# A change to a kernel

A Trainium2 kernel in raw Bass. Each change is traced through the code before it is run; then its result is given, and at the end why.

## The inputs

From the reference program:

~~~python
D_MODEL = 1024
BATCH = 1
SEQ = 512
DEPTH = 1
HG_HEADS = 4
HG_KDIM = 128
HG_VDIM = 128
HG_KWIDTH = HG_HEADS * HG_KDIM
HG_WIDTH = HG_HEADS * HG_VDIM
DA_HEADS = 4
DA_HEAD_DIM = 64
DA_WIDTH = DA_HEADS * 2 * DA_HEAD_DIM
MIX_WIDTH = HG_WIDTH + DA_WIDTH
IN_SIZES = (HG_KWIDTH, HG_KWIDTH, HG_WIDTH, HG_WIDTH, DA_WIDTH, DA_WIDTH, DA_WIDTH)
IN_WIDTH = sum(IN_SIZES)
D_FF = -(-8 * D_MODEL // (3 * 256)) * 256
CHUNK = 64
Q_BLOCK = 128
EPS = 1e-6
N_MOD = 6
HEAD_DIM = 64
NSA_HEADS = 8
NSA_KV_GROUPS = 2
NSA_REP = NSA_HEADS // NSA_KV_GROUPS
SB_HEADS = 8
CMP_BLOCK = 32
CMP_STRIDE = 16
CMP_HIDDEN = 2 * HEAD_DIM
SEL_BLOCK = 64
SEL_TOPK = 8
WINDOW = 512
SEL_Q_CHUNK = 64
D_FF_2 = -(-8 * D_MODEL // (3 * 256)) * 256
RMS_EPS = 1e-6
NEG_INF = -1e30
FORCE_PRIORITY = 1e4
ATTN_SCALE = 1.0 / math.sqrt(HEAD_DIM)
NSA_Q_DIM = NSA_HEADS * HEAD_DIM
NSA_KV_DIM = 6 * NSA_KV_GROUPS * HEAD_DIM
NSA_GATE_DIM = 3 * NSA_HEADS
SB_QKV_DIM = 3 * SB_HEADS * HEAD_DIM
def setup_inputs(seed=0):
    out = dict(first_inputs(seed))
    for name, value in second_inputs(seed + 1).items():
        if name != "x":
            out[name + "_2"] = value
    return out
def setup_inputs(seed=0):
    import zlib
    import numpy as np
    out = dict(_drawn_inputs(seed))
    spreads = {}
    factors = {'b_ada': 4.121,
     'norm1_w': 7.383,
     'hgrn_gnorm_w': 8.0,
     'diff_lambda_q1': 4.001,
     'diff_lambda_k1': 64.0,
     'diff_lambda_q2': 64.0,
     'diff_subln_w': 64.0,
     'norm2_w': 8.0,
     'cmp_pos_k_2': 200.0,
     'cmp_pos_v_2': 23.843,
     'diff_lambda_k2': 8.0}
    for name, (base, spread) in spreads.items():
        noise = np.random.default_rng([zlib.crc32(name.encode()), seed]).standard_normal(out[name].shape)
        drawn = base * np.exp(spread * noise) if base else spread * noise
        out[name] = __import__('jax').numpy.asarray(drawn.astype(out[name].dtype))
    for name, factor in factors.items():
        out[name] = (out[name] * factor).astype(out[name].dtype)
    return out
~~~

## The kernel

This version passes the check below. Parts that the changes do not touch are left out, as marked.

~~~python
import itertools
from contextlib import ExitStack
import concourse.bass as bass
from concourse import mybir
F32 = mybir.dt.float32
F32R = mybir.dt.float32r
I32 = mybir.dt.int32
ALU = mybir.AluOpType
ACT = mybir.ActivationFunctionType
AX_X = mybir.AxisListType.X
ds = bass.ds
P = 128
# ... lines 13 to 58 left out
def build(nc, t_in, out):
    PH, UNITS = plan()
    ctx = ExitStack()
    with ctx:
        base = 1280
        here = [base]
        def at(name, shape, dt=F32, where=None):
# ... lines 66 to 68 left out
            off = here[0] if where is None else where
            if where is None:
# ... lines 71 to 232 left out
        sb_m, sb_s, sb_r = sem("sb_m"), sem("sb_s"), sem("sb_r")
        a_z, a_b, a_m, a_e = sem("a_z"), sem("a_b"), sem("a_m"), sem("a_e")
        a_w, a_t, a_wt, a_pv = sem("a_w"), sem("a_t"), sem("a_wt"), sem("a_pv")
        pair_ok, mh_ok, ml_ok = sem("pair_ok"), sem("mh_ok"), sem("ml_ok")
        c_in, c_h, c_hb, c_hx, c_hg = (sem("c_in"), sem("c_h"), sem("c_hb"), sem("c_hx"), sem("c_hg"))
        c_kv, c_kvc, c_pos, c_ct = sem("c_kv"), sem("c_kvc"), sem("c_pos"), sem("c_ct")
        c_z, c_v, c_e, c_t, c_wt = sem("c_z"), sem("c_v"), sem("c_e"), sem("c_t"), sem("c_wt")
        v2_turn, v2_turned = sem("v2_turn"), sem("v2_turned")
        y_f, y_h, y_l = sem("y_f"), sem("y_h"), sem("y_l")
        o_n, o_t, o_c, stored = sem("o_n"), sem("o_t"), sem("o_c"), sem("stored")
        o_last, o_row_a, o_row_v = sem("o_last"), sem("o_row_a"), sem("o_row_v")
        block = ctx.enter_context(nc.Block())
        W = {n: t_in[n] for n in ("w_in", "w_out", "w_ffn_gate", "w_ffn_up", "w_ffn_down", "w_in_2", "w_proj_a_2",
                                  "w_proj_b_2", "w_out_2", "w_ffn_gate_2", "w_ffn_up_2", "w_ffn_down_2")}
        ADA = [t_in[n] for n in ("w_ada", "w_ada_2")]
        DOWN = [(0, 8), (8, 16), (16, 22)]
        def unit_source(name, i, c, snap):
            def tile(w, n, a=0, b=KT):
                if isinstance(n, int):
                    return w[n, :, a * P:b * P], b - a
                return w[bass.ds(snap(n), 1), :, a * P:b * P].rearrange("o p x -> (o p) x"), b - a
            if name in TILES:
                return tile(W["w_in"], TILES[name][i * PH[name].units + c])
            if name in ("out1a", "out1"):
                half = 0 if name == "out1a" else NT
                return tile(W["w_out"], c, half, half + NT)
            if name == "out2":
                return tile(W["w_out_2"], i * 2 + c)
            if name == "ff1":
                return tile(W[("w_ffn_gate", "w_ffn_up")[c]], i)
            if name == "ff2":
                return tile(W[("w_ffn_gate_2", "w_ffn_up_2")[c]], c if isinstance(i, int) and i == 0 else i + 1)
            if name == "x3":
                return tile(W[("w_ffn_up_2", "w_ffn_gate_2")[c]], c)
            if name in ("down1", "down2"):
                return tile(W["w_ffn_down" if name == "down1" else "w_ffn_down_2"], i * 2 + c // 3, *DOWN[c % 3])
            if name in ("qf2", "qg2", "qa2"):
                return tile(W["w_in_2"], ("qf2", "qg2", "qa2").index(name) + c)
            if name in ("x2", "kv2"):
                return tile(W["w_in_2"], 4 + (c if name == "x2" else KV_PARTS[c]))
            if name == "b2":
                return tile(W["w_in_2"], i * 2 + (11 + c))
            i0 = 4 if name == "mergeB" else 0
            if name != "mergeA" and c < 2:
                return tile(W["w_in_2"], i + (23 + 8 * c + i0))
            return tile(W[("w_proj_a_2", "w_proj_b_2")[c % 2]], i + i0, 0, 4)
        KV_PARTS = (6, 2, 4, 3, 5)
        NSA_TILES, ATT_TILES = 24, 36
        PARTS = ((0, 1), (2,), (3,))
        B2_UNITS, GATE_UNITS = 12, 8
        PORTIONS = [12] * ATT_TILES + [24] * 2
        FILL = {}
        for m_, n_ in enumerate(PORTIONS):
            done_ = sum(PORTIONS[:m_])
            FILL[m_] = (done_ // 24, done_ % 24, done_ % 24 + n_)
        def work(m):
            if m < NSA_TILES:
                return m // 6, (m // 3) % 2, PARTS[m % 3]
# ... lines 291 to 296 stand in the diff
        def closes(m):
            if not 0 <= m < ATT_TILES:
                return None
            pair, br, _ = work(m)
            return pair if m % 3 == 2 and br != 0 else None
        MOD_AFTER = {PH["a1"].u0 + n + 1: [MOD0 - 1 + n] for n in range(1, 13)}
        MOD_AHEAD = {PH["da1"].u0: [32]}
        MOD_STATES = {PH["da1"].u0 + 1: [33, 34]}
        for n_ in range(2):
            MOD_AFTER[PH["da1"].u0 + 2 * n_ + 1] = [35 + n_]
        for n_ in range(3):
            MOD_AFTER[PH["out1"].u0 + n_ + 1] = [37 + n_]
        for n_ in range(22):
            MOD_AFTER[PH["ff1"].u0 + 2 * n_ + 2] = [40 + 2 * n_, 41 + 2 * n_]
        MOD_AFTER[PH["down1"].u0 + 2] = [84, 85]
        for n_ in range(1, 11):
            MOD_AFTER[PH["down1"].u0 + 2 * n_ + 2] = [85 + n_]
        TILES = {"in1": [4, 0, 5, 6, 7, 8, 1, 9], "a1": [2, 10, 3, 11, 16, 20, 12, 13, 14, 15, 24, 17, 21, 25],
                 "da1": [18, 22, 26, 19, 23, 27]}
        DRAINED = {}
        for name_ in TILES:
            for n_, tile_ in enumerate(TILES[name_]):
                DRAINED[tile_] = PH[name_].a0 + n_ + 1
        A1_UNITS, STEPS, SLOTS = len(TILES["a1"]), 8 * HEADS1, 4 * HEADS1 + 4
        SLOT_END = [KT + (A1_UNITS - 1) * KT * (p + 1) // SLOTS for p in range(SLOTS)]
        def done_in(n):
            return sum(end < KT * (n + 1) for end in SLOT_END) if n else -1
        DRAIN_AT = {done_in(n) + 1: n for n in range(A1_UNITS)}
        SPLIT_IN, SPLIT_AT = {}, {0: 1}
        for n_ in range(2, A1_UNITS):
            t_ = done_in(n_ - 1)
            early = 2 * KT * n_ <= (SLOT_END[t_ - 1] if t_ else KT) + SLOT_END[t_]
            (SPLIT_IN if early else SPLIT_AT)[t_ if early else t_ + 1] = n_
        STEP_OF = [(2 * (p // 16) + p % 2, (p % 16) // 2) for p in range(STEPS)]
        GROWN = [sum(1 if s_ == 0 else 2 for _, s_ in STEP_OF[:p + 1]) for p in range(STEPS)]
        MERGED = [p + 1 + sum(1 for _, s_ in STEP_OF[:p + 1] if s_ == 7) for p in range(STEPS)]
        LAST_STEP = [p for h_ in range(HEADS1) for p in range(STEPS) if STEP_OF[p] == (h_, 7)]
        PACKED = [sum(1 for _, s_ in STEP_OF[:p + 1] if s_ < 7) for p in range(STEPS)]
        TURN_V, TURN_K = {1: 0, 2: 1, 13: 2, 14: 3}, {8: 0, 10: 1, 16: 2, 18: 3}
        SUM_U, HEAD_O = {9: 0, 11: 1, 17: 2, 19: 3}, {11: 0, 12: 1, 18: 2, 20: 3}
        VALUES_TURNED, KEYS_TURNED = (1, 2, 5, 6), (3, 4, 7, 8)
        DA_TILES_N = 3 * HEADS1
        V_AT = {3 * h + 2: h for h in range(HEADS1)}
        HG_AT = {3: 0, 4: 1, 6: 2, 7: 3}
        DA_FILL = {}
        for m_, (name_, n_, a_, b_) in enumerate(
                [("da1", n, a, a + 12) for n in range(3) for a in (0, 12)] + [("da1", 3, 0, 24), ("da1", 4, 0, 24)]
                + [("da1", 5, 0, 12), ("da1", 5, 12, 24), ("out1a", 0, 0, 12), ("out1a", 1, 0, 6),
                   ("out1a", 1, 6, 12), ("out1a", 2, 0, 12)]):
            DA_FILL[m_] = (PH[name_], n_, a_, b_, 3 * (KT if name_ == "da1" else NT))
        DA_BEGUN = [m_ for m_ in DA_FILL if DA_FILL[m_][2] == 0]
        DA_ENDED = [m_ for m_ in DA_FILL if DA_FILL[m_][3] == DA_FILL[m_][4]]
        OUT1_BANKS = [B[n] for n in (0, 2, 3, 1, 4, 5, 6, 7)]
        def spare(m):
            return B[2 + (m + 1) % 2]
        def da_fill(m):
            return DA_FILL.get(m)
        def over(eng, name, body, peel=False, part=None):
# ... lines 355 to 550 left out
        def _(pe):
            def passes(bank, slot, nk, rh, rl, k0, first, last, tiles=None):
                for k in range(nk):
                    if tiles is not None:
# ... lines 555 to 617 left out
            def beside_units(k_norm, banks, ph, c):
                def pair(k):
                    pe.wait_ge(n_uh, KT * k_norm + k + 1)
                    for n in range(2):
                        for w in (xh, xl):
                            nc.tensor.matmul(banks[n][:], w[k_norm][n][:, k * P:(k + 1) * P], uh[:, k, :],
                                             start=(k == 0 and w is xh), stop=False)
# ... lines 625 to 882 left out
            def da_scores(m):
                h, part = divmod(m, 3)
                if m == 0:
                    pe.wait_ge(g_a, MERGED[STEPS - 1])
                if m >= 2:
                    pe.wait_ge(zb_ok, 2 * (m - 1))
                if part == 0:
                    pe.wait_ge(drain_a, max(DRAINED[16 + h], DRAINED[20 + h]))
                for i in PARTS[part]:
                    for ab in range(2):
                        half = slice(64 * ab, 64 * ab + 64)
                        mm = nc.tensor.matmul(B[4 + 2 * (m % 2) + ab][:, place(m, i)],
                                              p1[half, 16 + h, i * P:(i + 1) * P],
                                              p1[half, 20 + h, 0:ZLEN[i]], start=True, stop=True)
                mm.then_inc(z_ok, 1)
# ... lines 898 to 904 left out
                    pe.wait_ge(v_turned, V_AT[m + 1] + 1)
                if m + 1 in HG_AT:
                    pe.wait_ge(mx_f, HG_AT[m + 1] + 1)
                for j in range(span_of(m) // P):
                    mm = nc.tensor.transpose(B[2 + m % 2][:, j * P:(j + 1) * P],
                                             z1[2 * (m % 3) + 1][:, j * P:(j + 1) * P], ident[:])
                mm.then_inc(t_ok, 1)
            def da_output(m):
                h, part = divmod(m, 3)
                pe.wait_ge(wt_ok, m + 1)
                if part == 0:
                    pe.wait_ge(v_turned, h + 1)
                    if h:
                        pe.wait_ge(o_kept, h)
                    else:
                        pe.wait_ge(drain_a, PH["da1"].a0)
                for i, j in ((i, j) for i in PARTS[part] for j in range(i + 1)):
                    turned = slice(place(m, i).start + j * P, place(m, i).start + (j + 1) * P)
                    mm = nc.tensor.matmul(B[0][:, i * P:(i + 1) * P], wt1[m % 2][:, turned],
                                          vd1[:, h % 2, j * P:(j + 1) * P], start=(j == 0), stop=(j == i))
                mm.then_inc(pv_ok, 1)
            def turn_mix(bank, src):
                for j in range(NT):
                    mm = nc.tensor.transpose(bank[:, j * P:(j + 1) * P], src[:, j * P:(j + 1) * P], ident[:])
                mm.then_inc(mx_t, 1)
            def da_spare(m):
                if m in V_AT:
                    h = V_AT[m]
                    pe.wait_ge(drain_a, DRAINED[24 + h])
                    for j in range(NT):
                        mm = nc.tensor.transpose(spare(m)[:, j * P:(j + 1) * P], p1[:, 24 + h, j * P:(j + 1) * P],
                                                 ident[:])
                    mm.then_inc(v_turn, 1)
                if m in HG_AT:
                    pe.wait_ge(mx_n, HG_AT[m] + 1)
                    for n, c in enumerate(CHUNK_AT):
                        bank = spare(m)[:, n * P:(n + 1) * P]
                        mm = nc.tensor.transpose(bank if c < 2 else bank[:, ::-1],
                                                 p1[:, 8 + HG_AT[m], c * P:(c + 1) * P], ident[:])
                    mm.then_inc(mx_t, 1)
            def fill1(m, second):
                if da_fill(m) is None:
                    return
                ph, n, m0, m1, end = da_fill(m)
                if m0 == 0 and not second:
                    take(ph, 0, n)
                    if ph.name == "da1" or n == 0:
                        pe.wait_ge(drain_a, ph.a0 + n)
                    else:
                        pe.wait_ge(drain_v, ph.d0 + n)
                    if ph.name == "out1a" and n == 0:
                        pe.wait_ge(mx_l, HEADS1)
                slot, cut = (ph.u0 + n) % 2, m0 + (m1 - m0) // 3
                rh, rl = (uh, ul) if ph.name == "da1" else (mixh, mixl)
                for k, p in (divmod(x, 3) for x in (range(cut, m1) if second else range(m0, cut))):
                    mm = nc.tensor.matmul(B[1][:], (wl if p == 2 else wh)[:, slot, k * P:(k + 1) * P],
                                          (rl if p == 1 else rh)[:, k, :], start=(k == 0 and p == 0),
                                          stop=(3 * k + p == end - 1))
# ... lines 963 to 970 stand in the diff
                if 2 <= m < DA_TILES_N + 2:
                    da_turn(m - 2)
                fill1(m, False)
                fill1(m, True)
            def out1_first(t):
                ph = PH["out1a"]
                slot = take(ph, 0, t)
                if t == 3:
                    pe.wait_ge(drain_v, ph.d0 + 3)
                elif t == 4:
                    pe.wait_ge(zb_ok, 2 * DA_TILES_N)
                passes(B[1] if t == 3 else B[t], slot, NT, mixh, mixl, 0, True, False)
            def turn_da_mix(h):
                pe.wait_ge(mx_n, HEADS1 + h + 1)
                if h == 0:
                    pe.wait_ge(wt_ok, DA_TILES_N)
                elif h == 2:
                    pe.wait_ge(o_kept, HEADS1)
                elif h == 3:
                    pe.wait_ge(mx_f, HEADS1 + 1)
                turn_mix((B[2], B[3], B[0], B[2])[h], p1[:, 24 + h, :])
            out1_first(3)
            out1_first(4)
            out1_first(5)
            turn_da_mix(0)
            turn_da_mix(1)
            turn_da_mix(2)
            out1_first(6)
            turn_da_mix(3)
            out1_first(7)
            ph = PH["out1"]
            for t in range(KT):
                slot = take(ph, 0, t)
                if t < 3:
                    pe.wait_ge(mx_f, HEADS1 + (3, 4, 2)[t])
                passes(OUT1_BANKS[t], slot, NT, mixh, mixl, NT, t < 3, True, (mx_l, NT) if t == 0 else None)
            norm(1)
            keep_busy(2, B[2])
            spread(B[7], rcol, n_col, 1, n_rstd)
            keep_busy(5, B[2])
            ffn("ff1", H1)
            down("down1", 0)
            unscaled_unit(PH["qf2"], 2)
            beside_units(2, (B[0], B[1]), PH["qg2"], 0)
            spread(B[6], rcolr, r_col, 1, r_rstd)
            query_unit(0)
            pe.wait_ge(c_in, 64)
            pe.wait_ge(drain_a, PH["x2"].a0 + 2)
            for jj in range(16):
                for n in range(2):
                    mm = nc.tensor.matmul(B[4][64 * n:64 * n + CWIDE, 0:P],
                                          kds[:, n].rearrange("p g t -> p (g t)")[
                                              :, 2 * jj:2 * jj + CSTRIDE * (CWIDE - 1) + 1:CSTRIDE],
                                          w1c[:, n, jj, :], start=(jj == 0), stop=(jj == 15), skip_group_check=True)
            mm.then_inc(c_h, 1)
            pe.wait_ge(c_pos, 32)
            for n in range(2):
                nc.tensor.matmul(B[5][:, n:n + 1], wfin[:, n, :], ones[:, 0:1], start=(n == 0), stop=(n == 1),
# ... lines 1029 to 1085 left out
                for k, p in (divmod(x, 3) for x in (range(cut, m1) if second else range(m0, cut))):
                    mm = nc.tensor.matmul(B[1][:], (wl if p == 2 else wh)[:, slot, k * P:(k + 1) * P],
                                          (ul if p == 1 else uh)[:, k, :], start=(k == 0 and p == 0),
                                          stop=(k == KT - 1 and p == 2))
                if second and m1 == 3 * KT:
                    mm.then_inc(unit_done, 1)
            def pair_scores(m):
                pair, br, parts = work(m)
                if m >= NSA_TILES + 2:
                    pe.wait_ge(sb_s, 4 * (m - NSA_TILES - 1))
                elif m >= 2:
                    pe.wait_ge(a_b, 2 * (m - 1))
                for i in parts:
                    for ab in range(2):
                        half = slice(64 * ab, 64 * ab + 64)
                        if m < NSA_TILES:
                            q, k = qa[half, pair, :], kdup[half, br, pair // 2, :]
                        else:
                            q, k = qkvb[half, pair - 4, :], qkvb[half, pair, :]
                        mm = nc.tensor.matmul(B[4 + 2 * (m % 2) + ab][:, place(m, i)], q[:, i * P:(i + 1) * P],
                                              k[:, 0:ZLEN[i]], start=True, stop=True)
                mm.then_inc(a_z, 1)
            def pair_turn(m):
                if m:
                    pe.wait_ge(a_wt, 2 * m)
                for ab in range(2):
                    pe.wait_ge(a_w, 2 * m + ab + 1)
                    for j in range(span_of(m) // P):
                        mm = nc.tensor.transpose(B[2 + ab][:, j * P:(j + 1) * P],
                                                 zt[2 * (m % 3) + ab][:, j * P:(j + 1) * P], ident[:])
                    mm.then_inc(a_t, 1)
            def pair_output(m):
                pair, br, parts = work(m)
                first = m % 3 == 0 and br != 1
                if first and pair:
                    pe.wait_ge(ml_ok, pair)
                if first and br == 0:
                    for ab in range(2):
                        r = (2 * pair + ab) % REP
                        nc.tensor.matmul(B[0][64 * ab:64 * ab + 64, :], vc[CPAD * r:CPAD * (r + 1), pair // 2, :],
                                         wct[CPAD * r:CPAD * (r + 1), pair // 2, :], start=True, stop=False,
                                         skip_group_check=True)
                pe.wait_ge(a_wt, 2 * m + 2)
                for i, j in ((i, j) for i in parts for j in range(i + 1)):
                    turned = slice(place(m, i).start + j * P, place(m, i).start + (j + 1) * P)
                    for ab in range(2):
                        if br is not None:
                            v = vsw[:, br, j * P + HD * (pair // 2):j * P + HD * (pair // 2) + HD]
                        else:
                            v = vbt[:, pair - 4, j * P + HD * ab:j * P + HD * ab + HD]
                        mm = nc.tensor.matmul(B[0][64 * ab:64 * ab + 64, i * P:(i + 1) * P], v,
                                              wt2[2 * (m % 2) + ab][:, turned],
                                              start=(i == 0 and br is None),
                                              stop=(closes(m) is not None and j == i), skip_group_check=True)
                mm.then_inc(a_pv, 1)
            pe.wait_ge(c_v, 2)
            pe.wait_ge(drain_a, PH["kv2"].a0 + 4)
# ... lines 1143 to 1156 stand in the diff
                split_fill = m == 0 or m in (NSA_TILES + 1, NSA_TILES + 2)
                if split_fill:
                    fill(m, False)
                if m == 0:
                    pe.wait_ge(v2_turned, 3)
                    pe.wait_ge(c_e, 6)
                    for g_ in range(GROUPS):
                        for i in range(NT):
                            mm = nc.tensor.transpose(B[2 + g_][:, i * P:(i + 1) * P],
                                                     zc[:, i, g_ * REP:(g_ + 1) * REP, :].rearrange("p r n -> p (r n)"),
                                                     ident[:])
                    mm.then_inc(c_t, 1)
                if m == 2:
                    pe.wait_ge(c_wt, 1)
                if m in (NSA_TILES + 1, NSA_TILES + 2):
                    pe.wait_ge(v2_turned, 2 * (m - NSA_TILES) + 3)
                if 2 <= m < ATT_TILES + 2:
                    pair_turn(m - 2)
                if not split_fill:
                    fill(m, False)
                fill(m, True)
            ph = PH["mergeA"]
            for i in range(ph.iters):
                for c in range(2):
                    slot = take(ph, i, c)
                    if i:
                        pe.wait_ge(drain_v, ph.d0 + 2 * i + c - 1)
                    elif c:
                        pe.wait_ge(ml_ok, 8)
                    passes(B[2 + c], slot, 4, mih, mil, 4 * c, True, True)
            ph = PH["mergeB"]
            for i in range(ph.iters):
                for c in range(4):
                    slot = take(ph, i, c)
                    if c < 2:
                        pe.wait_ge(drain_a, ph.a0 + max(0, 2 * i + c - 1))
                        passes(B[c], slot, KT, uh, ul, 0, True, True)
                    else:
                        pe.wait_ge(drain_v, ph.d0 + 2 * i + c - 3)
                        passes(B[c], slot, 4, mih, mil, 4 * (c - 2), True, True)
            out_proj("out2", yh, yl, (y_l, 0))
            ffn("ff2", H1 + FT)
            down("down2", FT, tiles_out=True)
            turn_out(KT - 2)
            norm(4)
            pe.wait_ge(o_last, 1)
            for j in range(NT):
                mm = nc.tensor.transpose(B[5 + j % 2][:, j * P:(j + 1) * P],
                                         resw[:, (KT - 1) % 2, j * P:(j + 1) * P], ident[:])
            mm.then_inc(o_t, 1)
        @block.scalar
        def _(act):
            A = nc.scalar.activation
            def square(k, t, scale=SQ_ROOT):
                if t >= 2:
                    act.wait_ge(ssq_ok, 6 * (k - 1) + max(t - 2, 1))
                elif k > 1:
                    act.wait_ge(ssq_ok, 6 * (k - 1))
# ... lines 1215 to 1223 left out
            def norm_u(nu, shift, unscaled=None):
                for t in range(KT):
                    act.wait_ge(n_t, KT * (nu - 1) + t + 1)
                    if unscaled is not None and t == 2:
# ... lines 1228 to 1242 left out
            def residual_squares(name, k, scale=None, beside=()):
                ph = PH[name]
                for t in range(KT):
                    act.wait_ge(drain_v, ph.d0 + t + 1)
                    square(k, t, SQ_ROOT if scale is None else scale[:, t:t + 1])
# ... lines 1248 to 1250 left out
                    if scale is not None:
# ... lines 1252 to 1417 left out
            for m in range(DA_TILES_N + 3):
# ... lines 1419 to 1430 left out
                if 2 <= m < DA_TILES_N + 2:
                    da_taken(m - 2)
                if m < DA_TILES_N:
# ... lines 1434 to 1436 left out
                if m in DA_ENDED and DA_FILL[m][0] is PH["da1"]:
# ... lines 1438 to 1513 left out
                if n == 0:
                    mm = A(gt[:], bank[:].rearrange("p (i c) -> p i c", i=NT)[:, :, 0:24], ACT.Copy)
                else:
                    mm = A(vsw[:, n - 1] if n < 3 else vbt[:, n - 3], bank[:], ACT.Copy)
                mm.then_inc(v2_turned, 1)
            kv_drain(0)
            act.wait_ge(c_kv, 1)
            A(kc[:], B[2][:, 0:GROUPS * CPAD].rearrange("p (g n) -> p g n", g=GROUPS), ACT.Copy).then_inc(c_kvc, 1)
            A(vc[:], B[3][:, 0:P].rearrange("p (g d) -> p g d", g=GROUPS), ACT.Copy).then_inc(c_kvc, 1)
            kv_drain(1)
            act.wait_ge(c_z, 1)
            for b in range(2):
                A(zs[:, b], B[6 + b][:], ACT.Copy).then_inc(c_ct, 1)
            kv_drain(2)
            take_tile(0)
            act.wait_ge(c_v, 4)
            zcf = zc[:].rearrange("p i h n -> p (i h n)")
            A(zcf, zcf, ACT.Exp, scale=SCALE).then_inc(c_e, 1)
            kv_drain(3)
            kv_drain(4)
            take_tile(1)
            take_tile(2)
            def fill_drain(m):
                if m not in FILL or FILL[m][2] < 3 * KT:
                    return
                n = FILL[m][0]
                ph, n = (PH["b2"], n) if n < B2_UNITS else (PH["gate2"], n - B2_UNITS)
                act.wait_ge(unit_done, ph.u0 + n + 1 + U1)
                if ph.name == "b2":
                    A(qkvb[:, n, :], B[1][:], ACT.Copy).then_inc(drain_a, 1)
                else:
                    A(gs[:, n // 2 + 4 * (n % 2), :], B[1][:], ACT.Sigmoid).then_inc(drain_a, 1)
            def take_pair(m):
                act.wait_ge(a_pv, m + 1)
                A(mih[:, closes(m), :], B[0][:], ACT.Copy).then_inc(mh_ok, 1)
            def pair_taken(m):
                if m >= 2:
                    act.wait_ge(a_pv, m - 1)
                for ab in range(2):
                    act.wait_ge(a_t, 2 * m + ab + 1)
                    A(wt2[2 * (m % 2) + ab][:, 0:span_of(m)], B[2 + ab][:, 0:span_of(m)],
                      ACT.Copy).then_inc(a_wt, 1)
            def pair_exps(m):
                act.wait_ge(a_m, m + 1)
                for ab in range(2):
                    for i in work(m)[2]:
                        c = 2 * i + ab
                        z = zt[2 * (m % 3) + ab][:, place(m, i)]
                        mm = A(z, z, ACT.Exp, bias=nmx[:, c:c + 1], scale=SCALE, accum_out=sums[:, c:c + 1])
                    mm.then_inc(a_e, 1)
            def pair_sigmoids(m):
                n = m - NSA_TILES
                for ab in range(2):
                    bank = B[4 + 2 * (m % 2) + ab][:, 0:span_of(m)]
                    act.wait_ge(sb_m, 2 * n + ab + 1)
                    if n >= 2:
                        act.wait_ge(sb_r, 2 * (n - 2) + ab + 1)
                    A(kp[2 * (m % 2) + ab][:, 0:span_of(m)], bank, ACT.Sigmoid, scale=-SCALE).then_inc(sb_s, 1)
# ... lines 1572 to 1579 stand in the diff
                if m < NSA_TILES:
                    pair_exps(m)
                elif m < ATT_TILES:
                    pair_sigmoids(m)
                if 2 <= m < ATT_TILES + 2:
                    pair_taken(m - 2)
                if m == 0:
                    act.wait_ge(c_t, 1)
                    A(wct[:, 0], B[2][:], ACT.Copy)
                    A(wct[:, 1], B[3][:], ACT.Copy).then_inc(c_wt, 1)
                fill_drain(m)
            act.wait_ge(ml_ok, 8)
            for i in range(KT):
                if i >= 4:
                    ph = PH["mergeB"]
                    for c in range(2):
                        act.wait_ge(unit_done, ph.u0 + 4 * (i - 4) + c + 1 + U1)
                        act.wait_ge(y_f, i + Y1)
                        A(ms[:, c], B[c][:], ACT.Sigmoid).then_inc(drain_a, 1)
                act.wait_ge(y_f, i + (Y1 + 1))
                A(yh[:, i, :], yf[:, 0], ACT.Copy).then_inc(y_h, 1)
            nc.scalar.preload_act_table(ACT.Sqrt)
            residual_squares("out2", 3, beside=(2, 3))
            norm_std(3)
            rounded(PH["ff2"].u0 + 1)
            norm_u(3, mod2[:, 24:32], PH["ff2"].u0)
            ffn_beside("ff2", FT)
            nc.scalar.preload_act_table(ACT.Sqrt)
            final_squares(4)
            norm_std(4)
            act.wait_ge(n_col, 4)
            act.wait_ge(o_c, KT - 1)
            act.wait_ge(o_t, KT)
            for j in (1, 3):
                A(outb[:, j, 0:D - P], outb[:, j, 0:D - P], ACT.Copy, scale=rcol[:, j:j + 1]).then_inc(o_row_a, 1)
                A(outb[:, j, D - P:D], B[5 + j % 2][:, j * P:(j + 1) * P], ACT.Copy, scale=rcol[:, j:j + 1]).then_inc(o_row_a, 1)
        @block.vector
        def _(v):
            V = nc.vector
            seq = [0]
            def split(u, slot, landed=None, nk=KT):
                v.wait_ge(w_in[slot], 16 * (u // 2 + 1 - FRONT // 2) if landed is None else landed)
                if isinstance(u, int) and u < FRONT + 2:
                    v.wait_ge(unit_done, u - FRONT + 1 + U1)
                else:
                    v.wait_ge(unit_done, u - 1 + U1)
                n = nk * P
                V.tensor_copy(wh[:, slot, 0:n], wraw[:, slot, 0:n]).then_inc(w_hi, 1)
                v.wait_ge(w_hi, u + 1)
                V.tensor_tensor(wl[:, slot, 0:n], wraw[:, slot, 0:n], wh[:, slot, 0:n].bitcast(F32),
                                ALU.subtract).then_inc(w_split, 1)
                if isinstance(u, int):
                    for j in MOD_AFTER.get(u, ()):
                        modulation(j)
            def ahead(ph, i, c, nk=KT):
                uc = ph.u0 + c + 1
                landed = None if isinstance(i, int) else i * (8 * ph.units) + 16 * (uc // 2 + 1 - FRONT // 2)
                split(i * ph.units + uc, uc % 2, landed, nk)
# ... lines 1638 to 2132 left out
            for m in range(DA_TILES_N + 3):
                if m - 1 in DA_ENDED and DA_FILL[m - 1][0] is PH["out1a"]:
# ... lines 2135 to 2137 left out
                if m < DA_TILES_N:
# ... lines 2139 to 2147 left out
                if 1 <= m <= DA_TILES_N:
# ... lines 2149 to 2157 left out
                if m in DA_BEGUN:
                    ph, n = DA_FILL[m][0:2]
                    if ph is PH["da1"] and n < 5:
                        split(ph.u0 + n + 1, (ph.u0 + n + 1) % 2)
                    else:
                        split_out1("out1a", 0 if ph is PH["da1"] else n + 1)
# ... lines 2164 to 2274 left out
            def rest_of_pair(pair):
                v.wait_ge(mh_ok, pair + 1)
                V.tensor_tensor(mil[:, pair, :], B[0][:], mih[:, pair, :].bitcast(F32),
                                ALU.subtract).then_inc(ml_ok, 1)
# ... lines 2279 to 2292 left out
                v.wait_ge(a_z, m + 1)
                if m == 2:
                    v.wait_ge(c_t, 1)
                for ab in range(2):
                    if m >= 3:
                        v.wait_ge(a_t, 2 * (m - 3) + ab + 1)
                    for i in parts:
                        c = 2 * i + ab
                        mm = V.tensor_tensor_reduce(zt[2 * (m % 3) + ab][:, place(m, i)],
                                                    B[4 + 2 * (m % 2) + ab][:, place(m, i)],
                                                    (dm3 if ab else dm2)[:, 384 - P * i:T], 1.0, -3.0e38,
                                                    ALU.add, ALU.max, mxs[:, c:c + 1])
                    mm.then_inc(a_b, 1)
                v.wait_ge(a_b, 2 * m + 2)
                cc = slice(2 * parts[0], 2 * parts[-1] + 2)
                V.tensor_scalar(nmx[:, cc], mxs[:, cc], -SCALE, None, ALU.mult).then_inc(a_m, 1)
            def pair_weights(m):
                pair, br, parts = work(m)
                cc = slice(2 * parts[0], 2 * parts[-1] + 2)
                v.wait_ge(a_e, 2 * m + 2)
                rlink(V.reciprocal(rcs[:, cc], sums[:, cc]))
                col = 6 * pair + 1 + br
                r = rcs[:, cc].rearrange("p (i h) -> p i h", h=2)
                rlink(V.tensor_tensor(r, r, gt[:, parts[0]:parts[-1] + 1, col:col + 4:3], ALU.mult))
                for ab in range(2):
                    for i in parts:
                        z = zt[2 * (m % 3) + ab][:, place(m, i)]
                        mm = V.tensor_scalar(z, z, rcs[:, 2 * i + ab:2 * i + ab + 1], None, ALU.mult)
                    mm.then_inc(a_w, 1)
            def pair_masked(m):
                parts = work(m)[2]
                v.wait_ge(a_z, m + 1)
                for ab in range(2):
                    for i in parts:
                        zd = B[4 + 2 * (m % 2) + ab][:, place(m, i).stop - P:place(m, i).stop]
                        mm = V.tensor_tensor(zd, zd, nst[:], ALU.add)
                    mm.then_inc(sb_m, 1)
            def pair_sticks(m):
                n = m - NSA_TILES
                for ab in range(2):
                    v.wait_ge(sb_s, 4 * n + 2 * ab + 2)
                    if n:
                        v.wait_ge(a_w, 2 * (m - 1) + ab + 1)
                    for i in work(m)[2]:
                        keep = kp[2 * (m % 2) + ab][:, place(m, i)]
                        r = rb[:, ab, place(m, i)]
                        mm = V.tensor_tensor_scan(r[:, ::-1], keep[:, ::-1], keep[:, ::-1], 1.0, ALU.mult, ALU.bypass)
                    mm.then_inc(sb_r, 1)
                    v.wait_ge(sb_r, 2 * n + ab + 1)
                    for i in work(m)[2]:
                        pp = place(m, i)
                        sgm = zt[2 * (m % 3) + ab][:, pp.start:pp.stop - 1]
                        mm = V.tensor_tensor(sgm, sgm, rb[:, ab, pp.start + 1:pp.stop], ALU.mult)
                    mm.then_inc(a_w, 1)
            for m in range(ATT_TILES + 2):
                if m < NSA_TILES:
                    if m % 6 == 0:
                        tables(m)
# ... lines 2351 to 2358 stand in the diff
                    pair_sticks(m - 1)
                fill_split(m)
            def unit_after(ph, i, c):
                u = i * ph.units + ph.u0 + c + 1
                short = PH["mergeA"].u0 <= u < PH["mergeB"].u0 or (
                    PH["mergeB"].u0 <= u < PH["out2"].u0 and (u - PH["mergeB"].u0) % 4 >= 2)
                split(u, u % 2, None, 4 if short else KT)
            def y_rest(i):
                v.wait_ge(y_h, i + 1)
                V.tensor_tensor(yl[:, i, :], yf[:, 0], yh[:, i, :].bitcast(F32), ALU.subtract).then_inc(y_l, 1)
            unit_after(PH["mergeA"], 0, 0)
            rest_of_pair(7)
            for i in range(KT):
                ph, j = (PH["mergeA"], i) if i < 4 else (PH["mergeB"], i - 4)
                for c in range(ph.units):
                    if i or c:
                        unit_after(ph, j, c)
                    if c == 0 and i:
                        y_rest(i - 1)
                for b in range(2):
                    if ph.name == "mergeB":
                        v.wait_ge(drain_a, ph.a0 + 2 * j + b + 1)
                    v.wait_ge(unit_done, ph.u0 + ph.units * j + ph.units - 2 + b + 1 + U1)
                    v.wait_ge(y_f, i + Y1)
                    gate = gs[:, i + 4 * b, :] if i < 4 else ms[:, b]
                    V.tensor_tensor(ms[:, b], gate, B[2 + b][:], ALU.mult).then_inc(drain_v, 1)
                v.wait_ge(drain_v, ph.d0 + 2 * j + 2)
                V.tensor_tensor(yf[:, 0], ms[:, 0], ms[:, 1], ALU.add).then_inc(y_f, 1)
            y_rest(KT - 1)
            gains(3, mod2, vt2, NORM_B, 32)
            v.wait_ge(n_res, KT)
            out2_residual(mod2[:, 16:24], mod2[:, 24:32])
            last_square(3)
            unscaled_low(3, KT - 1)
            norm_rstd(3)
            norm_u(3, mod2[:, 24:32], PH["ff2"].u0 + 1)
            ffn_beside("ff2", FT)
            add_residual("down2", mod2[:, 40:48])
            k = KT - 1
            v.wait_ge(drain_v, PH["down2"].d0 + KT + 1)
            v.wait_ge(o_t, k - 1)
            V.tensor_scalar(resw[:, k % 2], res[:, k, :], vt2[:, NORM_F + k:NORM_F + k + 1], None,
                            ALU.mult).then_inc(o_last, 1)
            norm_rstd(4)
            v.wait_ge(n_col, 4)
            v.wait_ge(o_t, KT)
            v.wait_ge(o_c, KT - 1)
            for j, a, b in ((0, 0, T), (0, T, D - P), (2, 0, D - P)):
                V.tensor_scalar(outb[:, j, a:b], outb[:, j, a:b], rcol[:, j:j + 1], None, ALU.mult).then_inc(o_row_v, 1)
                if b == T:
                    continue
                V.tensor_scalar(outb[:, j, D - P:D], B[5 + j % 2][:, j * P:(j + 1) * P], rcol[:, j:j + 1], None,
                                ALU.mult).then_inc(o_row_v, 1)
_INS = [
    "x", "c", "w_ada", "b_ada", "norm1_w", "w_in", "hgrn_lb_logits", "hgrn_gnorm_w", "diff_lambda_q1",
    "diff_lambda_k1", "diff_lambda_q2", "diff_lambda_k2", "diff_subln_w", "w_out", "norm2_w", "w_ffn_gate",
    "w_ffn_up", "w_ffn_down", "final_norm_w", "c_2", "w_ada_2", "b_ada_2", "norm_mix_g_2", "w_in_2",
    "cmp_pos_k_2", "cmp_w1_k_2", "cmp_w2_k_2", "cmp_pos_v_2", "cmp_w1_v_2", "cmp_w2_v_2", "w_proj_a_2",
# ... lines 2417 to 2461 left out
~~~

## The check

Each version is built for the chip and then run in the instruction-level simulator with its race detector on. The run must end, and the outputs must be finite and agree with the reference within bounds. A version can fail by a data race, a semaphore race, a deadlock, NaN or inf, wrong values, a read of memory that it has not written, or a refusal by the build. The simulator fills memory that was never written with NaN and refuses most reads of bytes that still belong to an earlier tile. The race detector takes semaphore waits and drains, with what follows from them, as order. Queue order serves between TensorE's matmuls and transposes, except in the row-tile case below; on another engine it does not order a compute instruction's write after an earlier compute instruction's read, whatever the distance. It also counts as data races, when nothing orders them, two engines on one PSUM bank and 32-partition quadrant, reads included; two matmuls from different row tiles of one tiling mode into one bank and quadrant; and two Pool instructions in which different Q7 cores both read or both write the same 16 partitions, the cores being counted from each operand's start partition. A wait on an engine's compute instruction covers its earlier compute instructions. Most reads of SBUF or PSUM bytes last written under another tensor's name are refused, padding included.

## Change 1, to the kernel above

~~~diff
--- before.py
+++ after.py
@@ -291,6 +291,7 @@
             return 4 + (m - NSA_TILES) // 3, None, PARTS[m % 3]
         def span_of(m):
             return 512 if m % 3 == 2 else 384
+        OUT_AT = [(m_ - 4, m_ - 3) if m_ >= 4 and m_ % 2 == 0 else () for m_ in range(ATT_TILES + 3)]
         def place(m, i):
             first = P if i == 1 else 0
             return slice(first, first + ZLEN[i])
@@ -963,8 +964,10 @@
                 if second and m1 == end:
                     mm.then_inc(unit_done, 1)
             for m in range(DA_TILES_N + 3):
-                if m < DA_TILES_N:
-                    da_scores(m)
+                if m % 2 or m == 0:
+                    for n in (m, m + 1) if m else (0,):
+                        if n < DA_TILES_N:
+                            da_scores(n)
                 if m >= 3:
                     da_output(m - 3)
                 da_spare(m)
@@ -1143,14 +1146,19 @@
             for m in range(ATT_TILES + 3):
                 if m == NSA_TILES:
                     pe.wait_ge(drain_a, PH["b2"].a0 + 8)
-                if m < ATT_TILES:
+                if OUT_AT[m] and closes(OUT_AT[m][0]) is not None:
+                    pair_output(OUT_AT[m][0])
+                if m % 2 == 0 and m < ATT_TILES:
                     pair_scores(m)
+                    pair_scores(m + 1)
                 if m == 0:
                     pe.wait_ge(drain_a, PH["kv2"].a0 + 5)
                     turn_tile(2)
-                if m >= 3:
-                    pair_output(m - 3)
+                for n in OUT_AT[m]:
+                    if n % 2 or closes(n) is None:
+                        pair_output(n)
                 if m in (NSA_TILES + 1, NSA_TILES + 2):
+                    pe.wait_ge(a_wt, 2 * (m - 2))
                     pe.wait_ge(drain_a, PH["b2"].a0 + B2_UNITS)
                     turn_tile(2 * (m - NSA_TILES) + 1)
                     turn_tile(2 * (m - NSA_TILES) + 2)
@@ -1572,8 +1580,9 @@
                     act.wait_ge(a_t, 2 * (m - 3) + ab + 1)
                     A(zt[2 * (m % 3) + ab][:, 0:span_of(m)], bank, ACT.Sigmoid, scale=SCALE).then_inc(sb_s, 1)
             for m in range(ATT_TILES + 3):
-                if closes(m - 3) is not None:
-                    take_pair(m - 3)
+                for n in OUT_AT[m]:
+                    if closes(n) is not None:
+                        take_pair(n)
                 if m in (NSA_TILES + 1, NSA_TILES + 2):
                     take_tile(2 * (m - NSA_TILES) + 1)
                     take_tile(2 * (m - NSA_TILES) + 2)
@@ -2351,8 +2360,9 @@
                     pair_biased(m)
                 elif m < ATT_TILES:
                     pair_masked(m)
-                if closes(m - 3) is not None:
-                    rest_of_pair(closes(m - 3))
+                for n in OUT_AT[m]:
+                    if closes(n) is not None:
+                        rest_of_pair(closes(n))
                 if 1 <= m <= NSA_TILES:
                     pair_weights(m - 1)
                 elif NSA_TILES < m <= ATT_TILES:
~~~

### Trace

1. The hunks, in order.
 - (a) New table `OUT_AT`: even m from 4 to 38 holds (m-4, m-3), every other m is empty. Length 39.
 - (b) PE first-attention loop: `da_scores` runs at m=0 for tile 0 and at odd m for m and m+1. Touches B[4..7], `z_ok`, `zb_ok`, `drain_a`.
 - (c) PE second loop: scores m and m+1 at even m, outputs in pairs, an even closing tile before the scores, and a new wait `pe.wait_ge(a_wt, 2 * (m - 2))` before the late `turn_tile` calls. Touches B[0], B[2..7], `a_z`, `a_pv`, `a_wt`.
 - (d) Activation loop: `take_pair` follows `OUT_AT`. Touches B[0], `mih`, `mh_ok`.
 - (e) Vector loop: `rest_of_pair` follows `OUT_AT`. Touches B[0], `mil`, `ml_ok`.

2. Coverage of (a). m=4 gives (0,1), m=6 gives (2,3), m=20 gives (16,17), m=38 gives (34,35): 36 tiles, once each and ascending. `closes` is set for 5, 11, 17, 23 and 26, 29, 32, 35. The even ones are 26 (m=30) and 32 (m=36), both first in their tuple. They run in the early branch; `n % 2 or closes(n) is None` then skips them. None is issued twice or lost, so the `a_pv` count stays in tile order.

3. Coverage of (b). m=0: 0; m=1: 1,2; m=3: 3,4; m=9: 9,10; m=11: 11, with 12 filtered by `n < DA_TILES_N`. All 12 tiles run in order.

4. Does scoring ahead in (b) reuse a bank too soon, or wait on the future? Tile n waits `zb_ok >= 2*(n-1)`, which is tile n-2 of the same bank parity. At m=1, tile 2 waits for 2 (tile 0); at m=9, tile 10 waits for 18 (tile 8). That needs Vector trip m-1, whose score tile PE issued at trip m-2 (trip 0 for m=1). `part == 0` falls on 0, 3, 6, 9; only tile 6 moves, to m=5. It waits for `DRAINED[18]` and `DRAINED[22]`, da1 units 0 and 1, which `DA_FILL` ends at m=1 and m=3. Unit 1 therefore precedes PE trip 5. No cycle in the printed lines.

5. A subtler question: did `z_ok` cover something more before? Formerly tile m's scores followed `da_turn(m-3)`, issued in PE trip m-1. For even m they now precede it. `da_turn` reads `z1[2 * (m % 3) + 1]`, the slot that tile m rewrites three tiles later. A Vector write guarded by `z_ok` alone would now race. The bias lines (2139 to 2147) are left out, so this stays open. The same structure in the second loop carries an explicit `v.wait_ge(a_t, 2 * (m - 3) + ab + 1)`, although old queue order had covered it too; that is evidence of style, not proof.

6. Score banks in (c). At m=0 tile 1 now writes B[6], B[7] before `turn_tile(2)`. Those banks were read by `A(zs[:, b], B[6 + b][:], ACT.Copy)`. PE waits `c_v >= 2` and `drain_a >= PH["kv2"].a0 + 4` before the loop. Activation issues the zs copies before `kv_drain(2)` and `kv_drain(3)`, so if each drain counts one, the wait covers them. The body of `kv_drain` and the bank of `turn_tile` are left out. The wait on `v2_turned >= 3` directly before transposes into B[2 + g_] suggests B[2]/B[3].

7. Later score trips. m=2: tile 3 waits `a_b >= 4`, tile 1. m=24: tile 25 waits `a_b >= 48`, tile 23, last user of B[6], B[7]. m=26: tile 27 waits `sb_s >= 8`, tile 25, at four increments a tile. m=34: tile 35 waits 40, tile 33. Each Vector or Activation producer sits in trip m-1 and needs scores already issued and, where it waits for one, `a_t` of a tile turned by PE trip m-2; `pair_sigmoids` also waits `sb_m` and, for n >= 2, `sb_r` of n-2. `qkvb` indices 0..7 are covered at m=24 by `b2.a0 + 8`. Closed.

8. Does an early `a_z` expose `zt`? Vector's `pair_biased` waits `a_t` for tile m-3, and `c_t` at m=2. `pair_sigmoids` waits `act.wait_ge(a_t, 2 * (m - 3) + ab + 1)` before writing `zt`, and `sb_r` of n-2 before `kp`. These waits name the reader, so the lost queue order does no harm there.

9. Late outputs against `wt2`, two slots per half. `pair_taken(m')` waits `a_pv >= m'-1`, output of tile m'-2. For m'=6, Activation trip 8 needs output 4, at PE trip 8 ahead of `pair_turn(6)`. For m'=7, trip 9 needs output 5, also PE trip 8. Output 5 needs `a_wt >= 12`, made in Activation trip 7, which needs output 3 from PE trip 6. The cycle does not close.

10. B[0] hand-over, odd closer: tile 5 is output at m=8; `take_pair(5)` at Activation trip 8 waits `a_pv >= 6`; Vector trip 8 runs `rest_of_pair(0)`. Tile 6 opens pair 1 at m=10 behind `ml_ok >= 1`. Even closer, m=30: output 26, scores 30 and 31, then output 27 waits `ml_ok >= 5`. Vector trip 30 runs `pair_masked(30)`, needing `a_z >= 31`, which was issued before that wait, then `rest_of_pair(4)` on `mh_ok >= 5`. Scores 31 need `sb_s >= 24`, tile 29, whose `sb_r` is tile 27's, in Vector trip 28. It closes.

11. m=36: output 32, then output 33 waits `ml_ok >= 7`, given by `rest_of_pair(6)` in Vector trip 36, one trip later than before. Does `fill_split(35)` block it? It would if it waited for unit 18, filled by PE later in trip 36. The body is left out. `split` waits for the unit two earlier, and unit 18 begins at m=36, so a split of unit 19 asks for unit 17, ended at m=35. The post-loop `unit_after(PH["mergeA"], 0, 0)` splits mergeA's second unit, which agrees with that pacing.

12. The end: tile 35 is output at m=38 and taken at Activation trip 38. Vector's loop stops at 37, and the existing `rest_of_pair(7)` after it supplies the last one. Index 38 is legal in `OUT_AT`.

13. `turn_tile` at m=25 and 26. Formerly `pair_output(m-3)` waited `a_wt >= 2*(m-3)+2` first. At m=25 no output runs; the new wait asks for 46, exactly tile 22's count. At m=26 it asks for 48, tile 23, which output 23 has already met. Tile 22 is taken in Activation trip 24, before `take_tile(3)`. Closed.

14. Row tiles: two score calls back to back use B[4], B[5] and B[6], B[7], one half of the rows per bank, so row tiles do not share a bank. On B[0] the order of writers is unchanged.

15. Weighing. Every printed chain closes on counts. The riskiest new access is tile 27's score write ahead of outputs 22 and 23, closed by `pe.wait_ge(sb_s, 4 * (m - NSA_TILES - 1))`. What remains is the unseen first-attention guard on `z1` (step 5), which would be a data race if absent. The forecast is a pass.

Verdict before the run: it passes the check (chance of passing: 77 in 100).

### Result

The version passed the check. It also gave the right result on a Trainium2 chip.

## Why change 1 passed

A near version failed with a data race:

~~~text
PsumBankConflict: PSUM bank conflict (core 0): Activation READ(bank2) and the earlier PE WRITE(bank2) both use PSUM bank 2, partitions 0-31, and nothing orders them: the earlier instruction is PE instruction #3869 and engine Activation is only synchronized with PE instructions through #3849.
Prior Instruction I-4349 :  PE Matmult wait:S[v2_turned]>=3 out=[dt.float32@bank2_set:[[512, 128], [1, 128]]] in=[dt.float32@ident_57_set:[[128, 128], [1, 128]], dt.float32@qkvb_121_set+4608:[[6144, 128], [1, 128]]] start_tensor_calc=True stop_tensor_calc=True is_transpose=True tile_size=(128, 128) tile_position=(0, 0) 
[cut]
~~~

From that version to this one:

~~~diff
--- before.py
+++ after.py
@@ -1159,4 +1159,5 @@
                         pair_output(n)
                 if m in (NSA_TILES + 1, NSA_TILES + 2):
+                    pe.wait_ge(a_wt, 2 * (m - 2))
                     pe.wait_ge(drain_a, PH["b2"].a0 + B2_UNITS)
                     turn_tile(2 * (m - NSA_TILES) + 1)
~~~

The easiest place to break was trip m=25, where `OUT_AT[25]` is empty. Before the change, `pair_output(22)` ran there ahead of the `turn_tile` calls and its `pe.wait_ge(a_wt, 2 * m + 2)` held PE until `a_wt` was 46, meaning Activation had copied both halves of tile 22 out of B[2] and B[3]. The pairing moves that output to m=26, so the `turn_tile` calls at m=25 lose the wait.

The other waits do not replace it. `drain_a` at `b2.a0 + B2_UNITS` reaches unit 11, drained in Activation trip 23, after `pair_taken(21)`; tile 22 is copied in trip 24. The printed `v2_turned>=3` can be met by `take_tile(0)` to `take_tile(2)`, before the loop.

The near version shows the loss. I-4349 is a PE transpose from `qkvb` +4608 (9 × 512, so row 9) into bank 2, unordered with an Activation read there. Likely this is `turn_tile(4)` against the `pair_taken(22)` read of B[2]; the message does not print the reader. The added `pe.wait_ge(a_wt, 2 * (m - 2))` asks for 46 and orders it. At m=26 it asks for 48, which output 23 has already awaited.

The deciding rule is in the check and the message: two engines on one bank and quadrant, reads included, need order. The Trainium skill's PSUM page also makes it a chip error.

The trace in hindsight. The forecast was right. Step 13 decided it: it found the wait lost with the moved output and closed it with 46 for tile 22 and 48 for tile 23, both recounted. Step 15 named tile 27's score write as the riskiest access, while the near version failed at `turn_tile`, which step 13 had already closed. Step 5 (the `z1` guard), step 6 (the `kv_drain` count and `turn_tile` banks) and step 11 (`fill_split`) rested on left-out bodies. The pass settles steps 5, 6 and 11 for the simulator; the message shows bank 2 for what is likely `turn_tile(4)`, not for the `turn_tile(2)` of step 6.

To carry over. When a change delays or batches a PE call on a queue, list the semaphore waits inside it and check which later PSUM writers in the old trip relied on them, above all in trips where the call no longer runs.
